# A change to a kernel

A Trainium2 kernel in raw Bass. Each change is traced through the code before it is run; then its result is given, and at the end why.

## The inputs

From the reference program:

~~~python
D_MODEL = 1024
BATCH = 1
SEQ = 256
DEPTH = 2
GRID_W = 64
CTX_LEN = 256
BLOCK = 128
EPS = 1e-6
ROPE_THETA = 10000.0
A_HEADS = 8
A_KV_HEADS = 2
A_HEAD_DIM = 128
A_Q = A_HEADS * A_HEAD_DIM
A_KV = A_KV_HEADS * A_HEAD_DIM
B_WIDTH = 512
B_CONV = 31
EVEN_IN = A_Q + 2 * A_KV + 2 * B_WIDTH
EVEN_OUT = A_Q + B_WIDTH
C_HEADS = 16
C_KV_HEADS = 2
C_HEAD_DIM = 64
C_WINDOW = 128
C_Q = C_HEADS * C_HEAD_DIM
C_KV = C_KV_HEADS * C_HEAD_DIM
D_INNER = 1024
D_HEAD_DIM = 64
D_HEADS = D_INNER // D_HEAD_DIM
D_STATE = 128
D_GROUPS = 2
D_CONV = 5
D_CHUNK = 128
D_XBC = D_INNER + 2 * D_GROUPS * D_STATE
ODD_CTX_LO = C_Q
ODD_CTX_HI = C_Q + 2 * C_KV + D_XBC + 2 * D_HEADS
ODD_IN = ODD_CTX_HI + D_INNER
ODD_OUT = C_Q + D_INNER
FFN_HIDDEN = -(-8 * D_MODEL // (3 * 256)) * 256
kernel_name = 'hybrid_prefix_diffusion_trunk'
~~~

The reference program's inputs, by name, type and shape:

~~~text
x: float32 [1, 256, 1024]
c: float32 [1, 1024]
ctx: float32 [1, 256, 1024]
c_ctx: float32 [1024]
mod_w: float32 [2, 1024, 6144]
mod_b: float32 [2, 6144]
norm1_g: float32 [2, 1024]
norm2_g: float32 [2, 1024]
ffn_w_in: float32 [2, 1024, 5632]
ffn_w_out: float32 [2, 2816, 1024]
ev_w_in: float32 [1, 1024, 2560]
ev_w_out: float32 [1, 1536, 1024]
ev_q_g: float32 [1, 128]
ev_k_g: float32 [1, 128]
ev_dw_w: float32 [1, 31, 512]
ev_dw_b: float32 [1, 512]
ev_cn_g: float32 [1, 512]
ev_cn_b: float32 [1, 512]
od_w_in: float32 [1, 1024, 3872]
od_w_out: float32 [1, 2048, 1024]
od_q_g: float32 [1, 64]
od_k_g: float32 [1, 64]
od_sink: float32 [1, 16]
od_conv_w: float32 [1, 5, 1536]
od_conv_b: float32 [1, 1536]
od_dt_bias: float32 [1, 2, 16]
od_A_log: float32 [1, 2, 16]
od_D: float32 [1, 16]
od_gnorm_g: float32 [1, 1024]
~~~

## The kernel

This version passes the check below. Parts that the changes do not touch are left out, as marked.

~~~python
import math
from contextlib import ExitStack
import numpy as np
import concourse.bass as bass
# ... lines 5 to 10 stand in the diff
P = 128
D = 1024
KD = D // P
LAT = 256
CTX = 256
T = LAT + CTX
TT = T // P
LT = LAT // P
# ... lines 19 to 25 left out
C_HEADS, C_HD, C_WINDOW = 16, 64, 128
# ... lines 27 to 91 left out
DWB, CNG, CNB, CVB, GNG, CVEC, AQG, AKG, CQG, CKG, CVW = 128, 132, 136, 140, 152, 160, 176, 177, 178, 179, 180
DWW = 240
VEC_N = 364
SH1, SC1, G1, SH2, SC2, G2 = 0, 8, 16, 24, 32, 40
class Chain:
    def __init__(self, eng, sem):
        self.eng, self.sem, self.n = eng, sem, 0
    def mark(self, ins):
        ins.then_inc(self.sem, 1)
        self.n += 1
        return self.n
    def need(self, count):
        self.eng.wait_ge(self.sem, count)
# ... lines 105 to 108 left out
def build_trunk(nc, a, out):
    with ExitStack() as ctx:
        def sem(name):
            return ctx.enter_context(nc.semaphore(name))
        def psum(name, shape):
            return ctx.enter_context(nc.psum_tensor(name, shape, F32))
# ... lines 115 to 118 left out
        def region(size):
            start = place[0]
            place[0] += (size + 31) // 32 * 32
            assert place[0] <= base + room, (place[0], base + room)
            return start
        def view(name, shape, offset, dtype=F32):
            return nc.alloc_sbuf_tensor_at(name, [P] + list(shape), dtype, offset=offset)
        r_x, r_h, r_big = region(KD * T * 4), region(2 * KD * T * 4), region(2 * 12 * T * 4)
        r_raw, r_split = region(RAW_SLOTS * 8192), region(4 * 8192)
        r_const, r_misc = region(CONST_N * 4), region(29632)
        X = view("X", [KD, T], r_x)
        Hhi = view("Hhi", [KD, T], r_h, F32R)
        Hlo = view("Hlo", [KD, T], r_h + KD * T * 4, F32R)
        hid_hi = view("hid_hi", [12, T], r_big, F32R)
        hid_lo = view("hid_lo", [12, T], r_big + 12 * T * 4, F32R)
        mixC_hi = view("mixC_hi", [16, LAT], r_big, F32R)
        mixC_lo = view("mixC_lo", [16, LAT], r_big + 16 * LAT * 4, F32R)
# ... lines 136 to 139 left out
        modc = view("modc", [512], region(2048))
        vec = view("vec", [VEC_N], region(VEC_N * 4))
        cvec = view("cvec", [KD, 32], region(1024))
        mod = view("mod", [DEPTH, 48, 2], region(768))
# ... lines 144 to 150 stand in the diff
        assert VEC_N == DWW + B_CONV * BT
        xin = view("xin", [TT, D], r_h)
        vrow = view("vrow", [3, P], r_big)
        x_rms = view("x_rms", [KD, T], r_h + KD * T * 4)
# ... lines 155 to 166 left out
        V = view("V", [TT, A_KV * A_HD], r_big + 8 * T * 4)
        Y = view("Y", [BT, T], r_big + 20 * T * 4)
        prob = view("prob", [3, T], r_h)
# ... lines 170 to 176 left out
        Q = view("Q", [KD, LAT], r_misc)
        Kc = view("Kc", [T], r_misc + 8192)
        K2 = view("K2", [2, T], r_misc + 10240)
        Vc = view("Vc", [TT, 2 * C_HD], r_misc + 14336)
# ... lines 181 to 184 left out
        dts = view("dts", [8, TT * 32], r_misc + 24576)
# ... lines 186 to 188 left out
        XC = view("XC", [10, T], r_xc)
        Cc = view("Cc", [S_GROUPS, LAT], r_xc + 10 * T * 4)
        HF = view("HF", [2, KD, T], r_h)
        XS = [HF[:, t // 2, 4 * (t % 2):4 * (t % 2) + 4, LAT:T] for t in range(TT)]
        XDT = [[HF[:, c, 4 * d:4 * d + 4, 0:LAT] for d in range(2)] for c in range(LT)]
        state = view("state", [4, 2, 512], r_big)
        Btok = view("Btok", [TT, S_GROUPS * S_STATE], r_big + 12288)
        XW = view("XW", [2, S_INNER], r_big + 16384)
# ... lines 197 to 204 stand in the diff
        CB = X[:, :, LAT:LAT + P]
        sqQ = [X[:, 2 * i:2 * i + 2, LAT:T] for i in range(2)]
        sqK = X[:, 4:6, LAT:T]
# ... lines 208 to 215 stand in the diff
        def cst(name, lo=0, hi=None, p0=0, p1=P):
            s, n = CONST_COLS[name]
            return const[p0:p1, s + lo:s + (n if hi is None else hi)]
# ... lines 219 to 226 stand in the diff
        S = {}
        def s(name):
            if name not in S:
                S[name] = sem(name)
            return S[name]
        raw_loaded = [s(f"raw_loaded{i}") for i in range(RAW_SLOTS)]
# ... lines 233 to 244 left out
        C_Q = C_HEADS * C_HD
        C_X = C_Q + 4 * C_HD
# ... lines 247 to 261 left out
        NW = lambda: sum(i[0] == "w" for i in stream)
# ... lines 263 to 275 left out
        C_OUT = NW()
# ... lines 277 to 313 left out
        def _(sp):
            for t in range(0, TT, LT):
                src = (a["x"] if t < LT else a["ctx"])[0]
                sp.dma_start(xin[:, t:t + LT, :], src.rearrange("(t p) d -> p t d", p=P)).then_inc(s("x_loaded"), 16)
# ... lines 318 to 381 left out
            sp.wait_ge(s("out_stored"), 16 * 2 * LT)
        def splitters(eng, kind):
            def split(w, it=None):
                r = w_raw[w]
                kt, cols = (8, BC) if it is not None else (stream[r][3], stream[r][5])
                n = kt * cols
                if kind == "hi":
                    eng.wait_ge(raw_loaded[r % RAW_SLOTS], at(16 * (r // RAW_SLOTS + 1), it, 16))
                    if w >= 2:
                        eng.wait_ge(block_done, at(w - 1, it, 4))
                    nc.scalar.activation(w_hi[:, w % 2, 0:n], raw[:, r % RAW_SLOTS, 0:n], ACT.Copy).then_inc(hi_split, 1)
                else:
                    eng.wait_ge(hi_split, at(w + 1, it, 4))
                    nc.vector.tensor_tensor(w_lo[:, w % 2, 0:n], raw[:, r % RAW_SLOTS, 0:n],
                                            w_hi[:, w % 2, 0:n].bitcast(F32), ALU.subtract).then_inc(lo_split, 1)
# ... lines 397 to 442 left out
        def _(pool):
            step = Chain(pool, s("pool_step"))
            nc.gpsimd.memset(U[:, :, :, :], 0.0).then_inc(s("pads_A"), 1)
            def norm_lo(n, t):
                for f in range(KD):
# ... lines 448 to 452 left out
                    nc.gpsimd.tensor_tensor(Hlo[:, f, 0:t], n_h[:, f % 4, 0:t], Hhi[:, f, 0:t].bitcast(F32),
                                            ALU.subtract).then_inc(s("h_lo"), 1)
# ... lines 455 to 489 left out
            pool.wait_ge(block_done, C_OUT)
# ... lines 491 to 506 left out
        def _(act):
            step = Chain(act, s("act_step"))
            split = splitters(act, "hi")
# ... lines 510 to 517 left out
            def square(n, f, t, updates=0):
# ... lines 519 to 522 left out
                A(n_sq[:, f % 2, 0:t], X[:, f, 0:t], ACT.Square).then_inc(s("sq_ready"), 1)
            for f in range(1, KD, 2):
                act.wait_ge(s("xT_done"), f + 1)
                A(X[:, f, :], acc[:, f % 4, :], ACT.Copy).then_inc(s("xT_act"), 1)
# ... lines 527 to 535 left out
            def norm(n, t, block):
                root(n, t)
                split(block)
                for f in range(KD):
                    act.wait_ge(s("h_ready"), KD * n + f + 1)
                    A(Hhi[:, f, 0:t], n_h[:, f % 4, 0:t], ACT.Copy).then_inc(s("h_hi"), 1)
            root(0, T)
            split(0)
            for f in range(KD):
                act.wait_ge(s("h_ready"), f + 1)
                A(Hhi[:, f, :], n_h[:, f % 4, :], ACT.Copy).then_inc(s("h_hi"), 1)
            nk = 0
            for n, (kind, _, _) in enumerate(blocksA):
# ... lines 549 to 552 left out
                if kind == "g":
                    A(sgate[:, 2 * n:2 * n + 2, :], acc[:, lo:lo + 2, :], ACT.Sigmoid).then_inc(read_act, 1)
                if kind in ("k", "q"):
# ... lines 556 to 561 left out
                    A(QK[:, 2 * nk:2 * nk + 2, :], acc[:, lo:lo + 2, :], ACT.Copy,
                      scale=vec[:, g0:g0 + 1]).then_inc(read_act, 1)
# ... lines 564 to 570 left out
            A(qsc[:, :, :], p5[:, 0:64].rearrange("p (t h) -> p t h", t=TT), ACT.Sqrt, scale=1.0 / A_HD,
              bias=epsc[:, 0:1]).then_inc(s("qsc_root"), 1)
            def attention(layer, units, O_hi, tile_units, pr, prT, nk_of, qcol, at_end, sink=None, between=None):
                n0 = layer * 32
                def out_hi(tile):
                    act.wait_ge(s("pv_done"), n0 + tile_units * (tile + 1))
                    w = tile_units * P if layer == 0 else LAT
                    A(O_hi[:, tile, 0:w], po[tile % 2][:, 0:w], ACT.Copy).then_inc(s("o_hi"), 1)
                def exp(u):
                    n = n0 + u
                    act.wait_ge(s("nb_ready"), n + 1)
                    if u >= 3:
                        act.wait_ge(s("pT_done"), n - 2)
                    c0, nkt = nk_of(u)
                    A(pr[:, u % 3, c0 * P:T], sbank[u % 3][:, c0 * P:T], ACT.Exp, scale=qcol(u),
                      bias=sm[:, u % 3, 1:2], accum_out=sm[:, u % 3, 2:3]).then_inc(s("exp_done"), 1)
                    if sink is not None:
                        A(sm[:, u % 3, 3:4], sink(u), ACT.Exp, bias=sm[:, u % 3, 1:2]).then_inc(s("sink_done"), 1)
                exp(0)
                for u in range(units):
                    if u + 1 < units:
                        exp(u + 1)
                    copy_T(u, n0 + u, nk_of, prT)
                    if u % tile_units == 1 and u > tile_units:
                        out_hi(u // tile_units - 1)
                    if between is not None:
                        between(u)
                at_end()
                out_hi(units // tile_units - 1)
            def copy_T(u, n, nk_of, prT):
# ... lines 601 to 604 left out
                A(prT[:, u % 2, 0:w], acc[:, 2 + u % 2, 0:w], ACT.Copy).then_inc(s("pT_copied"), 1)
# ... lines 606 to 611 left out
            def conv_activation():
                split(A_OUT + 1)
                act.wait_ge(s("var_mm"), BT)
                A(l_rt[:, :], pmod[:, :], ACT.Sqrt, scale=1.0 / B_WIDTH, bias=epsc[:, 0:1]).then_inc(s("lrt_ready"), 1)
                for n, i in enumerate(CONV_ORDER):
# ... lines 617 to 620 left out
                    step(A(yz[:, i % 2, :], yc[:, i, :], ACT.Silu, scale=vec[:, CNG + i:CNG + i + 1],
                           bias=vec[:, CNB + i:CNB + i + 1]))
                    A(hid_hi[:, 8 + i, :], yz[:, i % 2, :], ACT.Copy).then_inc(s("mixA_hi"), 1)
# ... lines 624 to 637 left out
            def ffn(l, t):
                w = FF[l][1]
                for half, nt in enumerate(HALF):
                    def gate(w, q, it, pair, per):
# ... lines 642 to 644 left out
                        A(f_gate[:, :, 0:t], acc[:, 0:2, 0:t], ACT.Silu).then_inc(read_act, 1)
                    def up(w, q, it, pair, per, hcol):
                        split(w + q + 2, it)
                        act.wait_ge(read_dve, at(FFN_READS[l][2 * half]["dve"] + pair + 1, it, per))
                        A(hcol, f_h[:, :, 0:t], ACT.Copy).then_inc(s("hid_hi_done"), 1)
# ... lines 650 to 655 left out
                    if nt % 4:
                        p_ = nt // 2 - 1
# ... lines 658 to 679 left out
            def xs_copy(k):
                act.wait_ge(s("xsT_done"), k + 1)
                A(xs_half(k), XS_BANK[k][:, :].rearrange("p (b n) -> p b n", b=2), ACT.Copy).then_inc(s("xs_act"), 1)
            for n, (kind, _, _) in enumerate(blocksC):
# ... lines 684 to 686 left out
                if n == 4:
# ... lines 688 to 691 left out
                    A(dts[:, 2, 0:32], ALOG, ACT.Exp).then_inc(s("spexp_ready"), 1)
# ... lines 693 to 704 left out
                if kind == "x":
# ... lines 706 to 716 left out
                    else:
                        A(XB[:, 10:12, 0, 2:2 + LAT], acc[:, lo:lo + 2, 0:LAT], ACT.Copy).then_inc(read_act, 1)
                elif kind == "dt":
                    A(dtT[0:32, :], acc[0:32, lo, :], ACT.Copy).then_inc(read_act, 1)
                elif kind == "kv":
                    step(A(sqK, acc[:, lo, :].rearrange("p (s t) -> p s t", s=2), ACT.Square))
                    step(A(Kc[:, :], acc[:, lo, :], ACT.Copy, scale=vec[:, CKG:CKG + 1]))
                    A(vT[:, :], acc[:, lo + 1, :], ACT.Copy).then_inc(read_act, 1)
                elif kind == "q":
# ... lines 726 to 730 left out
                    if nq == 0:
# ... lines 732 to 735 left out
                        A(Vc[:, :, :], pmod[:, :].rearrange("p (t n) -> p t n", t=TT), ACT.Copy).then_inc(s("v_ready"), 1)
# ... lines 737 to 742 left out
                elif kind == "z":
                    f = 2 * (n - 12)
                    A(Z[:, f:f + 2, :], acc[:, lo:lo + 2, 0:LAT], ACT.Silu).then_inc(read_act, 1)
            for k in range(4):
                act.wait_ge(s("xw_used"), (2, 2, 5, 5)[k])
                A(state[:, k // 2 * 2, k % 2, :], stbank[k // 2 * 4 + k % 2], ACT.Copy).then_inc(s("state_act"), 1)
            act.wait_ge(s("xw_used"), 6)
            def square_y(b):
                for f in (2 * b, 2 * b + 1):
# ... lines 752 to 754 left out
                    A(ysq[:, f % 2, :], XC[:, f, 0:LAT], ACT.Square).then_inc(s("ysq_ready"), 1)
            for k in range(16):
                act.wait_ge(s("seg_ready"), k + 1)
                A(seg[:, k % 4, :], seg[:, k % 4, :], ACT.Exp).then_inc(s("decay_ready"), 1)
                if k >= 4:
                    act.wait_ge(s("inter_mm"), k - 3)
                A(Cd[:, k % 4, :], RB[k % 3][:, :], ACT.Exp).then_inc(s("cexp_ready"), 1)
                if k % 4 == 1 and k > 4:
                    square_y(k // 4 - 1)
            square_y(3)
            act.wait_ge(s("qsc_copied"), 1)
# ... lines 766 to 779 stand in the diff
            act.wait_ge(s("oT_done1"), 4 * LT)
            A(otile[:, 1, 512:1024], OUT_BANK[1][1][:, :], ACT.Copy).then_inc(s("out_ready1"), 1)
        @block.vector
        def _(dve):
            step = Chain(dve, s("dve_step"))
            split = splitters(dve, "lo")
# ... lines 786 to 789 left out
            V_.tensor_copy(vec[:, :], p7[:, 0:VEC_N]).then_inc(s("vec_ready"), 1)
            for f in range(0, KD, 2):
                dve.wait_ge(s("xT_done"), f + 1)
                V_.tensor_copy(X[:, f, :], acc[:, f % 4, :]).then_inc(s("xT_dve"), 1)
            GROUPS = [(l, j) for l in range(DEPTH) for j in range(3)]
            def mod_copy(n):
                dve.wait_ge(mod_used, KD * (n + 1))
                V_.tensor_copy(modc[:, :], pmod[:, :]).then_inc(s("modc_ready"), 1)
            def mod_final(n):
                l, j = GROUPS[n]
                dve.wait_ge(s("modT_done"), n + 1)
                for v in range(2):
                    src = pmod[:, :].rearrange("p (b g c) -> p g b c", b=4, g=4)[:, :, :, v]
                    b0 = MODB + 48 * l + 16 * j
                    step(V_.tensor_tensor(mod[:, l, 16 * j:16 * j + 16, v].rearrange("p (g b) -> p g b", g=4), src,
                                          vec[:, b0:b0 + 16].rearrange("p (g b) -> p g b", g=4), ALU.add))
                norm_of = {0: (2 * l, SC1, N1G), 2: (2 * l + 1, SC2, N2G)}.get(j)
                if norm_of:
                    k, sc, g0 = norm_of
                    for v in range(2):
                        step(V_.scalar_tensor_tensor(out=gain[:, k, :, v], in0=mod[:, l, sc:sc + KD, v], scalar=1.0,
                                                     in1=vec[:, g0 + KD * l:g0 + KD * (l + 1)], op0=ALU.add,
                                                     op1=ALU.mult))
                V_.memset(ysum[:, 0:1], 0.0).then_inc(s("mod_ready"), 1)
            def scaled(f, t, o):
                return V_.tensor_tensor(o, X[:, f, 0:t], p6[:, 0:t], ALU.mult)
            def inverse_root(n, t):
                used = 32 * (t // P)
                dve.wait_ge(s("rt_ready"), n + 1)
                V_.reciprocal(n_rs[0:used, :], n_rt[0:used, :]).then_inc(s("rs_ready"), 1)
# ... lines 820 to 849 left out
            for f in range(2, KD + 2, 2):
# ... lines 851 to 854 left out
                V_.tensor_tensor(Hlo[:, f - 1, :], n_h[:, (f - 1) % 4, :], Hhi[:, f - 1, :].bitcast(F32),
                                 ALU.subtract).then_inc(s("h_lo_dve"), 1)
            def rope(out2, rot, tmp, cos, sin):
                step(V_.tensor_tensor(tmp, rot, sin, ALU.mult))
                step(V_.tensor_tensor(out2, out2, cos, ALU.mult))
                V_.tensor_tensor(out2, out2, tmp, ALU.add).then_inc(s("rope_done"), 1)
# ... lines 861 to 922 left out
            V_.tensor_copy(qrow[0:16, :], p7[0:16, :]).then_inc(s("qrow_ready"), 1)
# ... lines 924 to 929 left out
            V_.tensor_scalar(qsc[:, :, :], qsc[:, :, :], A_HD ** -0.5, None, ALU.mult).then_inc(s("qsc_ready"), 1)
            dve.wait_ge(s("qsc_ready"), 1)
            mod_final(1)
            def attention(layer, O_hi, O_lo, pr, nk_of, qcol, at_end, sink=None, between=None):
                n0 = 32 * layer
                def softmax_step(v, u):
                    if v is not None:
                        dve.wait_ge(s("s_done"), n0 + v + 1)
                        top = step.mark(V_.reduce_max(sm[:, v % 3, 0:1], sbank[v % 3][:, nk_of(v)[0] * P:T], AX.X))
                    if u is not None:
                        dve.wait_ge(s("exp_done"), n0 + u + 1)
                        total = sm[:, u % 3, 2:3]
                        if sink is not None:
                            dve.wait_ge(s("sink_done"), u + 1)
                            total = sm[:, u % 3, 6:7]
                            summed = step.mark(V_.tensor_tensor(total, sm[:, u % 3, 2:3], sm[:, u % 3, 3:4], ALU.add))
                    if v is not None and sink is not None:
                        step.need(top)
                        top = step.mark(V_.tensor_scalar(sm[:, v % 3, 5:6], sm[:, v % 3, 0:1], qcol(v), sink(v), ALU.mult,
                                                         ALU.max))
                    if u is not None:
                        if sink is not None:
                            step.need(summed)
                        inverse = step.mark(V_.reciprocal(sm[:, u % 3, 4:5], total))
                    if v is not None:
                        step.need(top)
                        if sink is not None:
                            ins = V_.tensor_scalar(sm[:, v % 3, 1:2], sm[:, v % 3, 5:6], -1.0, None, ALU.mult)
                        else:
                            ins = V_.tensor_scalar(sm[:, v % 3, 1:2], sm[:, v % 3, 0:1], qcol(v), -1.0, ALU.mult, ALU.mult)
                        ins.then_inc(s("nb_ready"), 1)
                    if u is not None:
                        step.need(inverse)
                        p_ = pr[:, u % 3, nk_of(u)[0] * P:T]
                        V_.tensor_scalar(p_, p_, sm[:, u % 3, 4:5], None, ALU.mult).then_inc(s("p_norm"), 1)
                def out_lo(tile):
                    dve.wait_ge(s("o_hi"), 8 * layer + tile + 1)
                    w = T if layer == 0 else LAT
                    V_.tensor_tensor(O_lo[:, tile, 0:w], po[tile % 2][:, 0:w], O_hi[:, tile, 0:w].bitcast(F32),
                                     ALU.subtract).then_inc(s("o_lo"), 1)
                softmax_step(0, None)
                softmax_step(1, None)
# ... lines 972 to 981 stand in the diff
                        out_lo(u // 4 - 1)
                    if between is not None:
                        between(u)
                at_end()
                out_lo(7)
            def conv_centre(u):
                for i in {21: (0, 1), 22: (2, 3)}.get(u, ()):
                    dve.wait_ge(s("mu_mm"), 1)
                    V_.scalar_tensor_tensor(out=yc[:, i, :], in0=pmod[:, :], scalar=-1.0 / B_WIDTH, in1=Y[:, i, :],
                                            op0=ALU.mult, op1=ALU.add).then_inc(s("yc_ready"), 1)
            def conv_norm():
                split(A_OUT + 1)
                dve.wait_ge(s("lrt_ready"), 1)
                step(V_.reciprocal(l_rt[:, :], l_rt[:, :]))
                for i in CONV_ORDER:
                    V_.tensor_tensor(yc[:, i, :], yc[:, i, :], l_rt[:, :], ALU.mult).then_inc(s("yn_ready"), 1)
                for n, i in enumerate(CONV_ORDER):
                    dve.wait_ge(s("mixA_hi"), n + 1)
                    V_.tensor_tensor(hid_lo[:, 8 + i, :], yz[:, i % 2, :], hid_hi[:, 8 + i, :].bitcast(F32),
                                     ALU.subtract).then_inc(s("mixA_lo"), 1)
            attention(0, hid_hi, hid_lo, prob, lambda u: (0, 4) if u % 4 < 2 else (2, 2),
                      lambda u: qsc[:, u % 4, u // 4:u // 4 + 1], conv_norm, between=conv_centre)
            def update(l, g0, pair, m, t, it=None):
                for i in range(2):
                    for v in range(t // LAT):
                        cols = slice(v * LAT, (v + 1) * LAT)
                        if it is None:
                            xs, gt = X[:, m + i, cols], mod[:, l, g0 + m + i, v:v + 1]
                        else:
                            xs = X[:, bass.ds(it * 4 + (m + i), 1), cols].rearrange("p a t -> p (a t)")
                            gt = mod[:, l, bass.ds(it * 4 + (g0 + m + i), 1), v:v + 1].rearrange("p a v -> p (a v)")
                        ins = V_.scalar_tensor_tensor(out=xs, in0=acc[:, 2 * pair + i, cols], scalar=gt, in1=xs,
                                                      op0=ALU.mult, op1=ALU.add)
                ins.then_inc(read_dve, 1)
            def out_projection(w, l, t, first=0):
                for n, (pair, _) in enumerate(OUT_ORDER[l]):
                    if n >= first:
                        split(w + n + 1)
                    if n in (2, 3, 5, 7):
                        dve.wait_ge(block_done, w + n + 1)
                        update(l, G1, pair % 2, 2 * pair, t)
# ... lines 1023 to 1028 stand in the diff
                for half, nt in enumerate(HALF):
                    R = FFN_READS[l][2 * half]
                    def up(w, q, it, pair, per, hi, lo):
                        split(w + q + 1, it)
                        dve.wait_ge(block_done, at(w + q + 1, it, 4))
                        dve.wait_ge(read_act, at(R["act"] + pair + 1, it, per))
                        V_.tensor_tensor(f_h[:, :, 0:t], acc[:, 2:4, 0:t], f_gate[:, :, 0:t], ALU.mult)\
                            .then_inc(read_dve, 1)
                        split(w + q + 2, it)
                        dve.wait_ge(s("hid_hi_done"), at(hid + pair + 1, it, per))
                        V_.tensor_tensor(lo, f_h[:, :, 0:t], hi.bitcast(F32), ALU.subtract).then_inc(s("hid_lo_done"), 1)
                        dve.wait_ge(s("hid_lo_done"), at(hid + pair + 1, it, per))
                    n_in = nt // 4
                    with dve.Fori(0, n_in) as it:
                        for p_ in range(2):
                            cols = bass.ds(it * 4 + 2 * p_, 2)
                            up(w, 2 * p_ + 1, it, p_, 2, hid_hi[:, cols, 0:t], hid_lo[:, cols, 0:t])
                    w += 4 * n_in
                    if nt % 4:
                        p_ = nt // 2 - 1
# ... lines 1049 to 1058 left out
                    else:
                        for q in range(8):
# ... lines 1061 to 1065 left out
                            if l == 1 and q == 6:
                                dve.wait_ge(s("oT_done0"), 4 * LT)
# ... lines 1068 to 1114 left out
            for n, (kind, _, _) in enumerate(blocksC):
                split(w + n + 1)
                if n == 13:
                    dve.wait_ge(s("aux_done"), 10)
                    V_.tensor_copy(qrowC, p7[0:16, 0:LAT]).then_inc(s("qrow_ready"), 1)
# ... lines 1120 to 1138 left out
                if n == 3:
                    dve.wait_ge(s("dtT_done"), 1)
                    dve.wait_ge(s("rows_loaded"), 64)
                    V_.tensor_tensor(dts[:, 0, :].rearrange("p (t h) -> p t h", t=TT),
                                     p7[:, 0:TT * 32].rearrange("p (t h) -> p t h", t=TT),
                                     DTB.unsqueeze(1).to_broadcast([P, TT, 32]), ALU.add).then_inc(s("dt_ready"), 1)
# ... lines 1145 to 1221 left out
            def gate_y(b):
                dve.wait_ge(s("intra_mm"), 4 * b + 4)
                dve.wait_ge(s("inter_mm"), 4 * b + 4)
                for i in range(2):
                    f = 2 * b + i
                    y = XC[:, f, 0:LAT]
                    step(V_.scalar_tensor_tensor(out=y, in0=y, scalar=Dcol[:, f:f + 1],
                                                 in1=acc[:, b, i * LAT:(i + 1) * LAT], op0=ALU.mult, op1=ALU.add))
# ... lines 1230 to 1232 left out
            for k in range(16):
# ... lines 1234 to 1236 left out
                sv = heads4(seg[:, k % 4, :])
                V_.tensor_tensor(sv, sv, CB[:, 4 * d + 2 * c + b // 2, :].unsqueeze(1).to_broadcast([P, 4, P]), ALU.mult)\
# ... lines 1239 to 1243 left out
                    segments(k + 2)
                if k % 4 == 0 and k:
                    gate_y(k // 4 - 1)
            gate_y(3)
# ... lines 1248 to 1272 stand in the diff
            ffn(1, LAT)
            dve.wait_ge(s("oT_done1"), 4 * LT)
            V_.tensor_copy(otile[:, 0, 512:1024], OUT_BANK[1][0][:, :]).then_inc(s("out_ready0"), 1)
        @block.tensor
        def _(pe):
            mm = nc.tensor.matmul
            ident = cst("ident")
            def T_(o, x, n=P):
                return nc.tensor.transpose(o, x, cst("ident", 0, n, 0, n))
            pe.wait_ge(s("const_loaded"), 16)
            pe.wait_ge(s("small_loaded"), 16 * (len(VECTORS) + 4))
            T_(p7[:, 0:128], vrow[:, 0, :])
            T_(p7[:, 128:240], vrow[0:112, 1, :], 112)
            T_(p7[:, 240:364], vrow[0:124, 2, :], 124).then_inc(s("vec_T"), 1)
            pe.wait_ge(s("x_loaded"), 32)
            for f in range(KD):
                if f >= 4:
                    pe.wait_ge(s("xT_act") if f % 2 else s("xT_dve"), (f - 4) // 2 + 1)
                for t in range(TT):
                    ins = T_(acc[:, f % 4, t * P:(t + 1) * P], xin[:, t, f * P:(f + 1) * P])
                ins.then_inc(s("xT_done"), 1)
            def mod_unit(m):
                n, k = m // KD, m % KD
                r = m_raw[m]
                pe.wait_ge(raw_loaded[r % RAW_SLOTS], 16 * (r // RAW_SLOTS + 1))
                if m == 0:
                    pe.wait_ge(s("cvec_ready"), 1)
                if k == 0 and n:
                    pe.wait_ge(s("mod_ready"), n)
                if k == 0 and n == 4:
                    pe.wait_ge(s("yrt_ready"), 1)
                for g in range(4):
                    ins = mm(pmod[32 * g:32 * g + 32, :], cvec[:, k, :], raw[:, r % RAW_SLOTS, g * 512:(g + 1) * 512],
                             start=(k == 0), stop=(k == KD - 1))
                ins.then_inc(mod_used, 1)
            def mod_T(n):
                pe.wait_ge(s("modc_ready"), n + 1)
                for b in range(4):
                    ins = T_(pmod[:, b * P:(b + 1) * P], modc[:, b * P:(b + 1) * P])
                ins.then_inc(s("modT_done"), 1)
# ... lines 1313 to 1405 left out
            def conv_sums(u):
# ... lines 1407 to 1413 left out
                for i in {23: (0, 1), 25: (2, 3)}.get(u, ()):
                    pe.wait_ge(s("yc_ready"), BT)
                    pe.wait_ge(s("yq_ready"), i + 1)
                    mm(pmod[:, :], cst("ones"), yq[:, i % 2, :], start=(i == 0), stop=(i == BT - 1)).then_inc(s("var_mm"), 1)
            def attention(layer, nk_of, scores, value, pr, prT, out_of):
                n0 = 32 * layer
                def S_(u):
                    if u >= 3:
                        pe.wait_ge(s("exp_done"), n0 + u - 2)
                    scores(u).then_inc(s("s_done"), 1)
                def turn(u):
                    pe.wait_ge(s("p_norm"), n0 + u + 1)
                    if u >= 2:
                        pe.wait_ge(s("pT_copied"), n0 + u - 1)
                    c0, nkt = nk_of(u)
                    for j in range(nkt):
                        ins = T_(acc[:, 2 + u % 2, j * P:(j + 1) * P], pr[:, u % 3, (c0 + j) * P:(c0 + j + 1) * P])
                    ins.then_inc(s("pT_done"), 1)
                def pv(u):
                    pe.wait_ge(s("pT_copied"), n0 + u + 1)
                    tile = u // 4
                    if u % 4 == 0 and tile >= 2:
                        pe.wait_ge(s("o_lo"), 8 * layer + tile - 1)
                    c0, nkt = nk_of(u)
                    for j in range(nkt):
                        ins = mm(out_of(u), value(u, c0 + j), prT[:, u % 2, j * P:(j + 1) * P], start=(j == 0),
                                 stop=(j == nkt - 1))
                    ins.then_inc(s("pv_done"), 1)
                S_(0)
                S_(1)
# ... lines 1444 to 1456 stand in the diff
                pv(31)
            def scoresA(u):
                h, t = u // 4, u % 4
                cols = slice(0, T) if t < LT else slice(LAT, T)
                return mm(sbank[u % 3][:, cols], QK[:, A_KV + h, t * P:(t + 1) * P], QK[:, h // 4, cols], start=True,
# ... lines 1462 to 1468 left out
            def out_block(l, n):
                w, kt, hi, lo, t, reads0, waits, norm = OUT[l]
                pair, part = OUT_ORDER[l][n]
                for sem_, count in waits.get(n, ()):
                    pe.wait_ge(sem_, count)
                if n in (4, 6):
                    pe.wait_ge(read_dve, reads0 + pair - 1)
                pe.wait_ge(lo_split, w + n + 1)
                w_h, w_l = split_block(w + n, kt)
                second = n in (2, 3, 5, 7)
                product([acc[:, 2 * (pair % 2) + m, 0:t] for m in range(2)], w_h, w_l,
                        lambda j: (hi[:, kt * part + j, 0:t], lo[:, kt * part + j, 0:t]), kt,
                        first=not second, last=second).then_inc(block_done, 1)
                square_sums(norm, n, t)
            OUT = ((A_OUT, 6, hid_hi, hid_lo, T, after_A_in["dve"],
# ... lines 1484 to 1490 stand in the diff
                      lambda u: po[(u // 4) % 2][:, (u % 4) * P:(u % 4 + 1) * P])
            for n in range(1, 8):
                out_block(0, n)
            def out_turn(half):
                for b in range(4):
# ... lines 1496 to 1498 left out
                    for c in range(LT):
                        T_(OUT_BANK[half][c][:, b * P:(b + 1) * P], X[:, f, c * P:(c + 1) * P])\
                            .then_inc(s(f"oT_done{half}"), 1)
            def ffn(l, t):
                w = FF[l][1]
                hid = sum(HALF) // 2 * l
                for half, nt in enumerate(HALF):
# ... lines 1506 to 1551 left out
            def auxC(m):
                if m == 0:
                    pe.wait_ge(read_act, C_READS[7][1])
                    mm(p5[:, :], cst("pair"), sqK, start=True, stop=True)
                    mm(p6[:, 0:LAT], cst("rotC"), Kc[:, 0:LAT], start=True, stop=True).then_inc(s("aux_done"), 1)
# ... lines 1557 to 1667 left out
            def decays(k):
# ... lines 1669 to 1671 left out
                mm(RB[k % 3][:, :], cst("ones"), rx[:, k % 4, :], start=True, stop=True).then_inc(s("R_mm"), 1)
# ... lines 1673 to 1682 left out
            for k in range(16):
# ... lines 1684 to 1690 left out
                for h in range(4):
                    ins = mm(outs[h], XDT[c][d][:, b, h * S_HD:(h + 1) * S_HD], seg[:, k % 4, h * P:(h + 1) * P],
                             start=(k % 4 == 0 and h < 2), stop=False, skip_group_check=True)
# ... lines 1694 to 1698 left out
                for h in range(4):
                    hh = 4 * (b % 2) + h
                    ins = mm(outs[h], state[:, st, b // 2, hh * S_HD:(hh + 1) * S_HD], Cd[:, k % 4, h * P:(h + 1) * P],
                             start=False, stop=(k % 4 == 3), skip_group_check=True)
                ins.then_inc(s("inter_mm"), 1)
                if k + 3 < 16:
                    decays(k + 3)
                if k % 4 == 2 and k > 4:
                    sum_y(k // 4 - 1)
            sum_y(3)
# ... lines 1709 to 1725 stand in the diff
            out_turn(1)
SEG = [(b, c, d) for b in range(4) for c, d in ((0, 0), (1, 0), (1, 1), (0, 1))]
SEG_STATE = {(0, 0): 0, (1, 0): 1, (1, 1): 2, (0, 1): 3}
XS_TILES = (2, 3, 0, 1)
# ... lines 1730 to 1735 left out
    (("after", 0, 0),), (("before", 1, 1),),
]
POOL_TAPS = 21
CONV_DVE = (BT - 1) * B_CONV - (B_CONV - POOL_TAPS) + 1
# ... lines 1740 to 1748 stand in the diff
def kernel(**inputs):
    import concourse.bacc as bacc
    from concourse.bass_utils import run_bass_kernel_spmd
    nc = bacc.Bacc("TRN2", target_bir_lowering=False, num_devices=1)
# ... lines 1753 to 1761 left out
~~~

## The check

Each version is built for the chip and then run in the instruction-level simulator with its race detector on. The run must end, and the outputs must be finite and agree with the reference within bounds. A version can fail by a data race, a semaphore race, a deadlock, NaN or inf, wrong values, a read of memory that it has not written, or a refusal by the build. The simulator fills memory that was never written with NaN and refuses most reads of bytes that still belong to an earlier tile.

## Change 1, to the kernel above

~~~diff
--- before.py
+++ after.py
@@ -5,6 +5,7 @@
 from concourse import mybir
 F32 = mybir.dt.float32
 F32R = mybir.dt.float32r
+BF16 = mybir.dt.bfloat16
 ALU = mybir.AluOpType
 ACT = mybir.ActivationFunctionType
 AX = mybir.AxisListType
@@ -144,7 +145,10 @@
         gain = view("gain", [4, KD, 2], region(256))
         rows = view("rows", [96], region(384))
         qsc = view("qsc", [TT, 16], region(256))
-        sm = view("sm", [3, 8], region(96))
+        r_sm = region(192)
+        sm, smC = view("sm", [3, 8], r_sm), view("smC", [3, 8, 2], r_sm)
+        identB = view("identB", [P], region(256), BF16)
+        maskB = view("maskB", [2, P], region(512), BF16)
         ysum = view("ysum", [4], region(32))
         epsc = view("epsc", [1], region(32))
         DTB, ALOG, DSK, SINK = rows[:, 0:32], rows[:, 32:64], rows[:, 64:80], rows[:, 80:96]
@@ -197,8 +201,8 @@
         Cd = view("Cd", [4, 512], r_big + 16384)
         Dcol = view("Dcol", [KD], region(32))
         ysq = view("ysq", [2, LAT], r_misc + 24576 + 512)
-        yrs = view("yrs", [LAT], r_h + 26624)
-        yN = view("yN", [2, LAT], r_h + 27648)
+        yN = view("yN", [KD, LAT], r_h + 20480)
+        yrs = view("yrs", [LAT], r_h + 28672)
         EX = view("EX", [12, 16], r_xc + 22528)
         PL = view("PL", [4, 16], r_xc + 22528 + 768)
         DW = view("DW", [6, 16], r_xc + 22528 + 1024)
@@ -208,8 +212,8 @@
         kroot = X[:, 6:8, LAT:T]
         qrowC = X[0:16, 4, LAT:T]
         ropeC = modc[:, :].rearrange("p (s t) -> p s t", s=2)
-        probC = view("probC", [3, T], r_h + 16384)
-        probTC = view("probTC", [2, T], r_h + 22528)
+        probC = view("probC", [3, 2, T], r_h)
+        probTC = view("probTC", [2, 2, T], r_h + 12288)
         f_gate = view("f_gate", [2, T], r_misc)
         f_h = view("f_h", [2, T], r_misc + 4096)
         otile = view("otile", [LT, D], r_h)
@@ -219,8 +223,8 @@
         acc = psum("acc", [P, 4, 512])
         pmod = psum("pmod", [P, 512])
         p5 = psum("p5", [P, 512])
-        p6 = psum("p6", [P, 512])
-        p7 = psum("p7", [P, 512])
+        p67 = psum("p67", [P, 2, 512])
+        p6, p7 = p67[:, 0, :], p67[:, 1, :]
         sbank = [acc[:, 0, :], acc[:, 1, :], p7[:, :]]
         po = [p5, p6]
         stbank = [acc[:, 0, :], acc[:, 1, :], acc[:, 2, :], acc[:, 3, :], p5[:, :], p6[:, :], pmod[:, :], p7[:, :]]
@@ -766,14 +770,38 @@
             A(qsc[:, 0:LT, :], qsc[:, 0:LT, :], ACT.Sqrt, scale=1.0 / C_HD, bias=epsc[:, 0:1]).then_inc(s("qsc_root"), 1)
             act.wait_ge(s("ssy_mm"), KD)
             A(yrs[:, :], pmod[:, 0:LAT], ACT.Sqrt, scale=1.0 / S_INNER, bias=epsc[:, 0:1]).then_inc(s("yrt_ready"), 1)
-            def gated_hi(u):
-                if 2 <= u < 2 + KD:
-                    act.wait_ge(s("yn_C"), u - 1)
-                    A(mixC_hi[:, 8 + u - 2, :], yN[:, u % 2, :], ACT.Copy).then_inc(s("mixC_hi_done"), 1)
-            attention(1, 32, mixC_hi, 4, probC, probTC, lambda u: (0, 4),
-                      lambda u: qsc[:, (u // 2) % 2, 2 * (u // 4) + u % 2:2 * (u // 4) + u % 2 + 1],
-                      lambda: split(C_OUT + 1), lambda u: SINK[:, 2 * (u // 4) + u % 2:2 * (u // 4) + u % 2 + 1],
-                      gated_hi)
+            def gated_hi(p):
+                if 1 <= p <= 4:
+                    for f in (2 * p - 2, 2 * p - 1):
+                        act.wait_ge(s("yn_C"), f + 1)
+                        A(mixC_hi[:, 8 + f, :], yN[:, f, :], ACT.Copy).then_inc(s("mixC_hi_done"), 1)
+            def exp_pair(p):
+                tile, t = p // 2, p % 2
+                act.wait_ge(s("nbC_ready"), p + 1)
+                if p >= 3:
+                    act.wait_ge(s("pTC_done"), p - 2)
+                for e in range(2):
+                    h = 2 * tile + e
+                    A(probC[:, p % 3, e, :], acc[:, 2 * (p % 2) + e, :], ACT.Exp, scale=qsc[:, t, h:h + 1],
+                      bias=smC[:, p % 3, 1, e:e + 1], accum_out=smC[:, p % 3, 2, e:e + 1]).then_inc(s("expC_done"), 1)
+                act.wait_ge(s("skC_ready"), p + 1)
+                A(smC[:, p % 3, 3, :], smC[:, p % 3, 7, :], ACT.Exp).then_inc(s("sinkC_done"), 1)
+            def out_hi_C(tile):
+                act.wait_ge(s("pvC_done"), 2 * tile + 2)
+                A(mixC_hi[:, tile, :], p5[:, 0:LAT], ACT.Copy).then_inc(s("o_hi"), 1)
+            exp_pair(0)
+            for p in range(PAIRS):
+                if p + 1 < PAIRS:
+                    exp_pair(p + 1)
+                act.wait_ge(s("pTC_done"), p + 1)
+                if p >= 2:
+                    act.wait_ge(s("pvC_done"), p - 1)
+                A(probTC[:, p % 2, :, :], p67[:, :, :], ACT.Copy).then_inc(s("pTC_copied"), 1)
+                if p % 2 == 0 and p:
+                    out_hi_C(p // 2 - 1)
+                gated_hi(p)
+            split(C_OUT + 1)
+            out_hi_C(KD - 1)
             out_projection(C_OUT, 3, LAT, after_C_in["dve"], 1)
             norm(3, LAT, FF[1][1] + 1)
             ffn(1, LAT)
@@ -972,10 +1000,10 @@
                 softmax_step(None, 0)
                 for u in range(32):
                     softmax_step(u + 2 if u + 2 < 32 else None, u + 1 if u + 1 < 32 else None)
-                    if u in MOD_TURN[layer]:
-                        mod_copy(2 + 2 * layer + MOD_TURN[layer].index(u))
-                    if u - 1 in MOD_TURN[layer]:
-                        mod_final(2 + 2 * layer + MOD_TURN[layer].index(u - 1))
+                    if u in MOD_TURN:
+                        mod_copy(2 + MOD_TURN.index(u))
+                    if u - 1 in MOD_TURN:
+                        mod_final(2 + MOD_TURN.index(u - 1))
                     if layer == 0:
                         conv_taps(3 if u % 4 >= 2 else 2)
                     if u % 4 == 1 and u > 4:
@@ -1023,6 +1051,8 @@
             out_projection(A_OUT, 0, T, 1)
             norm(1, T)
             split(FF[0][1] + 1)
+            V_.tensor_copy(identB[:, :], cst("ident")).then_inc(s("maskB_ready"), 1)
+            V_.tensor_copy(maskB[:, :, :], cst("mask").rearrange("p (t n) -> p t n", t=2)).then_inc(s("maskB_ready"), 1)
             def ffn(l, t):
                 w = FF[l][1]
                 hid = sum(HALF) // 2 * l
@@ -1248,25 +1278,66 @@
             dve.wait_ge(s("qsc_root"), 2)
             step(V_.reciprocal(qsc[:, 0:LT, :], qsc[:, 0:LT, :]))
             step(V_.tensor_scalar(qsc[:, 0:LT, :], qsc[:, 0:LT, :], C_HD ** -0.5, None, ALU.mult))
-            def gated_norm(u):
-                if u == 1:
+            def gated_norm(p):
+                if p == 0:
                     dve.wait_ge(s("yrt_ready"), 1)
                     step(V_.reciprocal(yrs[:, :], yrs[:, :]))
-                if 3 <= u < 3 + KD:
-                    f = u - 3
-                    dve.wait_ge(s("mixC_hi_done"), f + 1)
-                    V_.tensor_tensor(mixC_lo[:, 8 + f, :], yN[:, f % 2, :], mixC_hi[:, 8 + f, :].bitcast(F32),
-                                     ALU.subtract).then_inc(s("mixC_lo_done"), 1)
-                    dve.wait_ge(s("mixC_lo_done"), f + 1)
-                if 1 <= u < 1 + KD:
-                    f = u - 1
-                    V_.scalar_tensor_tensor(out=yN[:, f % 2, :], in0=XC[:, f, 0:LAT], scalar=vec[:, GNG + f:GNG + f + 1],
-                                            in1=yrs[:, :], op0=ALU.mult, op1=ALU.mult).then_inc(s("yn_C"), 1)
-                    dve.wait_ge(s("yn_C"), u)
-            attention(1, mixC_hi, mixC_lo, probC, lambda u: (0, 4),
-                      lambda u: qsc[:, (u // 2) % 2, 2 * (u // 4) + u % 2:2 * (u // 4) + u % 2 + 1],
-                      lambda: split(C_OUT + 1), lambda u: SINK[:, 2 * (u // 4) + u % 2:2 * (u // 4) + u % 2 + 1],
-                      gated_norm)
+                if p < 4:
+                    for f in (2 * p, 2 * p + 1):
+                        V_.scalar_tensor_tensor(out=yN[:, f, :], in0=XC[:, f, 0:LAT],
+                                                scalar=vec[:, GNG + f:GNG + f + 1], in1=yrs[:, :], op0=ALU.mult,
+                                                op1=ALU.mult).then_inc(s("yn_C"), 1)
+                if 2 <= p < 6:
+                    for f in (2 * p - 4, 2 * p - 3):
+                        dve.wait_ge(s("mixC_hi_done"), f + 1)
+                        V_.tensor_tensor(mixC_lo[:, 8 + f, :], yN[:, f, :], mixC_hi[:, 8 + f, :].bitcast(F32),
+                                         ALU.subtract).then_inc(s("mixC_lo_done"), 1)
+            def softmax_pairs(v, u):
+                if v is not None:
+                    tile, t, sv = v // 2, v % 2, smC[:, v % 3, :, :]
+                    heads2 = slice(2 * tile, 2 * tile + 2)
+                    dve.wait_ge(s("sC_done"), v + 1)
+                    top = step.mark(V_.reduce_max(sv[:, 0, :], acc[:, 2 * (v % 2):2 * (v % 2) + 2, :], AX.X))
+                if u is not None:
+                    su = smC[:, u % 3, :, :]
+                    dve.wait_ge(s("expC_done"), 2 * u + 2)
+                    dve.wait_ge(s("sinkC_done"), u + 1)
+                    summed = step.mark(V_.tensor_tensor(su[:, 6, :], su[:, 2, :], su[:, 3, :], ALU.add))
+                if v is not None:
+                    step.need(top)
+                    top = step.mark(V_.tensor_tensor(sv[:, 5, :], sv[:, 0, :], qsc[:, t, heads2], ALU.mult))
+                if u is not None:
+                    step.need(summed)
+                    inverse = step.mark(V_.reciprocal(su[:, 4, :], su[:, 6, :]))
+                if v is not None:
+                    step.need(top)
+                    top = step.mark(V_.tensor_tensor(sv[:, 5, :], sv[:, 5, :], SINK[:, heads2], ALU.max))
+                    step.need(top)
+                    V_.tensor_scalar(sv[:, 1, :], sv[:, 5, :], -1.0, None, ALU.mult).then_inc(s("nbC_ready"), 1)
+                    V_.scalar_tensor_tensor(out=sv[:, 7, :], in0=sv[:, 5, :], scalar=-1.0, in1=SINK[:, heads2],
+                                            op0=ALU.mult, op1=ALU.add).then_inc(s("skC_ready"), 1)
+                if u is not None:
+                    step.need(inverse)
+                    for e in range(2):
+                        p_ = probC[:, u % 3, e, :]
+                        V_.tensor_scalar(p_, p_, su[:, 4, e:e + 1], None, ALU.mult).then_inc(s("pC_norm"), 1)
+            def out_lo_C(tile):
+                dve.wait_ge(s("o_hi"), 8 + tile + 1)
+                V_.tensor_tensor(mixC_lo[:, tile, :], p5[:, 0:LAT], mixC_hi[:, tile, :].bitcast(F32), ALU.subtract)\
+                    .then_inc(s("o_lo"), 1)
+            softmax_pairs(0, None)
+            softmax_pairs(1, 0)
+            for p in range(PAIRS):
+                softmax_pairs(p + 2 if p + 2 < PAIRS else None, p + 1 if p + 1 < PAIRS else None)
+                if p in MOD_TURN_C:
+                    mod_copy(4 + MOD_TURN_C.index(p))
+                if p - 1 in MOD_TURN_C:
+                    mod_final(4 + MOD_TURN_C.index(p - 1))
+                if p % 2 == 0 and p:
+                    out_lo_C(p // 2 - 1)
+                gated_norm(p)
+            split(C_OUT + 1)
+            out_lo_C(KD - 1)
             out_projection(C_OUT, 1, LAT, 1)
             norm(3, LAT)
             split(FF[1][1] + 1)
@@ -1444,13 +1515,13 @@
                 for u in range(32):
                     if u + 2 < 32:
                         S_(u + 2)
-                    if u in MOD_STEPS[layer]:
-                        mod_unit(KD * (2 + 2 * layer) + MOD_STEPS[layer][u])
+                    if u in MOD_STEPS:
+                        mod_unit(KD * 2 + MOD_STEPS[u])
                     turn(u)
                     if u:
                         pv(u - 1)
-                    if u in MOD_TURN[layer]:
-                        mod_T(2 + 2 * layer + MOD_TURN[layer].index(u))
+                    if u in MOD_TURN:
+                        mod_T(2 + MOD_TURN.index(u))
                     if layer == 0:
                         conv_sums(u)
                 out_block(layer, 0)
@@ -1484,7 +1555,7 @@
                     {0: ((s("exp_done"), 32), (s("o_lo"), 6)), 1: ((s("pT_copied"), 32),),
                      2: ((s("o_lo"), 8), (s("mixA_lo"), 4))}, 1),
                    (C_OUT, 8, mixC_hi, mixC_lo, LAT, after_C_in["dve"],
-                    {0: ((s("exp_done"), 64), (s("mixC_lo_done"), 8)), 1: ((s("pT_copied"), 64),),
+                    {0: ((s("expC_done"), 2 * PAIRS - 2), (s("mixC_lo_done"), 8)), 1: ((s("expC_done"), 2 * PAIRS),),
                      2: ((s("o_lo"), 16),)}, 3))
             attention(0, lambda u: (0, 4) if u % 4 < 2 else (2, 2), scoresA,
                       lambda u, j: V[:, j, (u // 16) * P:(u // 16 + 1) * P], prob, probT,
@@ -1709,17 +1780,53 @@
             pe.wait_ge(s("k2_ready"), 1)
             pe.wait_ge(s("yg_ready"), KD)
             pe.wait_ge(s("cexp_ready"), 16)
-            def scoresC(u):
-                tile, t, e = u // 4, (u // 2) % 2, u % 2
-                rows_ = slice(64 * e, 64 * e + 64)
-                mm(sbank[u % 3], Q[rows_, tile, t * P:(t + 1) * P], K2[rows_, tile // 4, :], start=True, stop=False,
-                   skip_group_check=True)
+            pe.wait_ge(s("maskB_ready"), 2)
+            def scores_pair(p):
+                tile, t = p // 2, p % 2
+                if p >= 2:
+                    pe.wait_ge(s("expC_done"), 2 * p - 2)
+                for e in range(2):
+                    rows_ = slice(64 * e, 64 * e + 64)
+                    mm(acc[:, 2 * (p % 2) + e, :], Q[rows_, tile, t * P:(t + 1) * P], K2[rows_, tile // 4, :],
+                       start=True, stop=False, skip_group_check=True)
                 o = 1 - t
-                return mm(sbank[u % 3][:, o * P:(o + 1) * P], ident, cst("mask", t * P, (t + 1) * P), start=False,
-                          stop=True, skip_group_check=True)
-            attention(1, lambda u: (0, 4), scoresC, lambda u, j: Vc[:, j, (u // 16) * C_HD:(u // 16 + 1) * C_HD], probC,
-                      probTC, lambda u: po[(u // 4) % 2][64 * (u % 2):64 * (u % 2) + 64,
-                                                       ((u // 2) % 2) * P:((u // 2) % 2 + 1) * P])
+                for e in range(2):
+                    ins = mm(acc[:, 2 * (p % 2) + e, o * P:(o + 1) * P], identB[:, :], maskB[:, t, :], start=False,
+                             stop=True, skip_group_check=True)
+                ins.then_inc(s("sC_done"), 1)
+            def turn_pair(p):
+                pe.wait_ge(s("pC_norm"), 2 * p + 2)
+                if p:
+                    pe.wait_ge(s("pTC_copied"), p)
+                for e in range(2):
+                    for j in range(TT):
+                        ins = T_(p67[:, e, j * P:(j + 1) * P], probC[:, p % 3, e, j * P:(j + 1) * P])
+                ins.then_inc(s("pTC_done"), 1)
+            def pv_pair(p):
+                tile, t = p // 2, p % 2
+                pe.wait_ge(s("pTC_copied"), p + 1)
+                if t == 0 and tile:
+                    pe.wait_ge(s("o_lo"), 8 + tile)
+                for j in range(TT):
+                    for e in range(2):
+                        ins = mm(p5[64 * e:64 * e + 64, t * P:(t + 1) * P],
+                                 Vc[:, j, tile // 4 * C_HD:(tile // 4 + 1) * C_HD], probTC[:, p % 2, e, j * P:(j + 1) * P],
+                                 start=(j == 0), stop=(j == TT - 1))
+                ins.then_inc(s("pvC_done"), 1)
+            scores_pair(0)
+            scores_pair(1)
+            for p in range(PAIRS):
+                if p + 2 < PAIRS:
+                    scores_pair(p + 2)
+                for k in MOD_STEPS_C.get(p, ()):
+                    mod_unit(KD * 4 + k)
+                turn_pair(p)
+                if p:
+                    pv_pair(p - 1)
+                if p in MOD_TURN_C:
+                    mod_T(4 + MOD_TURN_C.index(p))
+            out_block(1, 0)
+            pv_pair(PAIRS - 1)
             for n in range(1, 8):
                 out_block(1, n)
             ffn(1, LAT)
@@ -1740,9 +1847,12 @@
 OUT_ORDER = ([(0, 0), (1, 0), (0, 1), (1, 1), (2, 0), (2, 1), (3, 0), (3, 1)],
              [(0, 1), (1, 1), (0, 0), (1, 0), (2, 1), (2, 0), (3, 1), (3, 0)])
 CONV_ORDER = (2, 3, 0, 1)
-MOD_STEPS = ({**{u: u for u in range(8)}, **{u: u - 2 for u in range(10, 18)}},
-             {16 * g + u: 8 * g + k for g in range(2) for k, u in enumerate((1, 2, 4, 6, 8, 10, 12, 13))})
-MOD_TURN = ((8, 18), (14, 30))
+MOD_STEPS = {**{u: u for u in range(8)}, **{u: u - 2 for u in range(10, 18)}}
+MOD_TURN = (8, 18)
+PAIRS = C_HEADS * LT // 2
+MOD_STEPS_C = {8 * g + p: [8 * g + k for k in ks] for g in range(2)
+               for p, ks in enumerate(((0,), (1, 2), (3,), (4, 5), (6,), (7,)))}
+MOD_TURN_C = (6, 14)
 INPUTS = ["x", "c", "ctx", "c_ctx", "mod_w", "mod_b", "norm1_g", "norm2_g", "ffn_w_in", "ffn_w_out", "ev_w_in",
           "ev_w_out", "ev_q_g", "ev_k_g", "ev_dw_w", "ev_dw_b", "ev_cn_g", "ev_cn_b", "od_w_in", "od_w_out",
           "od_q_g", "od_k_g", "od_sink", "od_conv_w", "od_conv_b", "od_dt_bias", "od_A_log", "od_D", "od_gnorm_g"]
~~~

### Trace

1. The diff in order.
- `BF16` is named.
- `r_sm = region(192)` carries `sm` and `smC`; `identB` (256 B) and `maskB` (512 B) are new.
- `yN` becomes [8,256] at r_h+20480, and `yrs` moves to r_h+28672.
- `probC` becomes [3,2,T] at r_h, and `probTC` [2,2,T] at r_h+12288.
- `p6` and `p7` become slices of `p67`.
- ACT gets `gated_hi`, `exp_pair`, `out_hi_C` and a pair loop.
- DVE's layer-0 turns lose their layer index, and it casts `identB` and `maskB`.
- DVE gets `gated_norm`, `softmax_pairs` and `out_lo_C`.
- PE gets `scores_pair`, `turn_pair` and `pv_pair`; the `OUT[1]` waits change.
- `MOD_STEPS`, `MOD_TURN` and `PAIRS` are redefined or added.

2. Space in r_h. The region is 2*8*512*4 = 32768 B. `probC` is 0..12288, `probTC` 12288..20480, `yN` 20480..28672, `yrs` 28672..29696: disjoint and inside. Elsewhere growth is 96+256+512 = 864 B. `RAW_SLOTS` and `room` are left out, so no total can be formed.

3. Does `probC` now overwrite live data in HF[0] (XDT, XS)? PE reads XDT inside `for k in range(16)`, before `sum_y(3)` and the scores. The first ACT write of `probC` waits `nbC_ready` 1, which follows `sC_done` 1 on a later matmul; the Trainium skill says matmuls complete in program order. `yrs` waits `ssy_mm` KD, likewise behind the scan, and `yN` follows `yrt_ready`. Closed for the printed readers.

4. PSUM. acc 4 + pmod + p5 + p67 2 = 8 banks, as before. `p67[:, 0, :]` is [P,512], and the printed uses slice it as before. Does the first `turn_pair` hit old readers of p6/p7? It waits `pC_norm` 2, which lies behind everything earlier on DVE and, through `expC_done`, on ACT. Before scoring, PE also waits `cexp_ready` 16 and `yg_ready` KD, which cover RB and acc.

5. Scores. p=0 uses acc 0,1; p=1 uses 2,3; p=2 waits `expC_done` 2, both exps of pair 0; p=15 waits 28, pairs 0..13. DVE's max precedes the exps through `nbC_ready`. The two 64-row matmuls are different row tiles but write different banks (2*(p%2)+e), so the row-tile collision does not arise.

6. Mask operands. `identB` and `maskB` are both bf16, cast by DVE with two increments of `maskB_ready`; PE waits for 2 before scoring. DVE's read of the identity columns of `const` lies behind `vec_T`, behind PE's `const_loaded`. The mask matmul has start=False over columns whose bits the score matmul set, so it adds. A large negative mask survives bf16 rounding in effect; its value is left out, but only a value at the fp32 extreme would round to inf. Identity entries are exact.

7. Softmax pair. `reduce_max` of [P,2,512] along X gives [P,2] into row 0. Row 5 = max*qsc after `need(top)`, then max with SINK after another need, then rows 1 and 7 after a third. ACT waits `nbC_ready` for row 1 and `skC_ready` for row 7. Row 7 is sink-m, and its Exp matches the old sink term. Row 2 is read after `expC_done` 2u+2, row 3 after `sinkC_done` u+1, row 6 after `need(summed)`, row 4 after `need(inverse)`. Head index 2*tile+e and t match old u = 4*tile+2*t+e.

8. Slots of `smC` and `probC`, modulo 3. For pair 3 in slot 0, DVE already waited `expC_done` 2 and `sinkC_done` 1, so ACT's reads of rows 1 and 7 of pair 0 are over. ACT writing `probC` for p=3 waits `pTC_done` 1, the transposes of pair 0. ACT's rows 2 and 3 for pair 3 follow `nbC_ready` 4, after DVE completed `summed` for pair 0. Nothing is left open.

9. Transposes and copies. `turn_pair(1)` waits `pTC_copied` 1, so p67 is read out. The ACT copy at p=2 writes `probTC` slot 0 after `pvC_done` 1. ACT reads both banks, and PE's next write to them waits for that copy.

10. Is interleaving e inside j in `pv_pair` harmful, as two open groups in p5 with start at j=0? e=0 writes partitions 0-63 and e=1 64-127. The Trainium skill (PSUM) says the zero region is the bank by the quadrants written, and groups in different quadrants are independent. The t=1 start clears t=0's bits but not its data, and t=0 is finished. For the simulator's group check, `mod_unit` keeps four groups open across partitions of pmod the same way without the skip flag.

11. p5 is now single. `pv_pair(2)` waits `o_lo` 9 = `out_lo_C(0)`, at DVE p=2, after `o_hi` 9 at ACT p=2, after `pvC_done` 2, from PE p=2. PE p=2 needs `expC_done` 6 (ACT p=1), `pC_norm` 6 (DVE p=1) and `pTC_copied` 2 (ACT p=1). No cycle. Last: `pv_pair(14)` at PE p=15 waits `o_lo` 15, tile 6 at DVE p=14; tile 7 comes after the loops, following `pvC_done` 16.

12. Start-up. DVE `softmax_pairs(1, 0)` waits `sC_done` 2, already issued, and `expC_done` 2 from `exp_pair(0)`, needing `nbC_ready` 1. Then `softmax_pairs(2, 1)` needs scores of 2 (`expC_done` 2) and exps of 1 (`nbC_ready` 2). Progress holds.

13. Gated path. DVE p=0..3 writes yN[0..7]; ACT p=1..4 copies f=2p-2, 2p-1 after `yn_C` f+1; DVE p=2..5 subtracts after `mixC_hi_done` f+1, which also implies completion of its own yN write. The removed self-waits guarded two-slot reuse, and eight slots remove the reuse. `mixC_lo_done` reaches 8.

14. Modulation. PE units: p=0:32, p=1:33,34, p=2:35, p=3:36,37, p=4:38, p=5:39; then 40..47 at p=8..13. `mod_copy(4)` at DVE p=6 waits `mod_used` 40, `mod_T(4)` at PE p=6, `mod_final(4)` at DVE p=7. Unit 40 at p=8 waits `mod_ready` 5, given. Group 5 ends at p=14 and 15. Unit 32 waits `yrt_ready`, protecting pmod. Load order across these units is the same as before; SP's lines are left out.

15. Output projection. `PAIRS` = 16. Block 0 uses acc 0,1 and waits `expC_done` 30, covering pair 14; block 1 uses acc 2,3 and waits 32. Block 2 reads tiles 0..7 after `o_lo` 16 (8+8). Block 0 needs `lo_split` C_OUT+1, independent of `split(C_OUT + 1)` at the end, so the late `pv_pair(15)` cannot block it.

16. Weighing: the waits on the new semaphores close on printed lines. The riskiest new access is the reuse of the single p5 by `pv_pair(2)`, closed by `pe.wait_ge(s("o_lo"), 8 + tile)`. Residual risk lies in omitted lines: the space limit and r_h views. The forecast is that the run ends with matching outputs.

Verdict before the run: it passes the check (chance of passing: 85 in 100).

### Result

The version passed the check. It also gave the right result on a Trainium2 chip.

## Why change 1 passed

A near version failed with a data race:

~~~text
PsumBankConflict: PSUM bank conflict (core 0): Activation READ(p5) and the earlier PE WRITE(p5) both use PSUM bank 5, partitions 0-31, and nothing orders them: the earlier instruction is PE instruction #4040 and engine Activation is only synchronized with PE instructions through #4033.
Prior Instruction I-8508 :  PE Matmult out=[dt.float32@p5_set+256:[[512, 64], [1, 128]]] in=[dt.float32@probTC_123_set+384:[[2048, 128], [1, 128]], dt.float32@Vc_101_set+384:[[512, 128], [1, 64]]] start_tensor_calc=False stop_tensor_calc=True tile_size=(128, 64) tile_position=(0, 0) 
[cut]
~~~

From that version to this one:

~~~diff
--- before.py
+++ after.py
@@ -228,5 +228,4 @@
         sbank = [acc[:, 0, :], acc[:, 1, :], p7[:, :]]
         po = [p5, p6]
-        poC = [p5[:, 0:LAT], p5[:, LAT:2 * LAT]]
         stbank = [acc[:, 0, :], acc[:, 1, :], acc[:, 2, :], acc[:, 3, :], p5[:, :], p6[:, :], pmod[:, :], p7[:, :]]
         S = {}
@@ -790,5 +789,5 @@
             def out_hi_C(tile):
                 act.wait_ge(s("pvC_done"), 2 * tile + 2)
-                A(mixC_hi[:, tile, :], poC[tile % 2], ACT.Copy).then_inc(s("o_hi"), 1)
+                A(mixC_hi[:, tile, :], p5[:, 0:LAT], ACT.Copy).then_inc(s("o_hi"), 1)
             exp_pair(0)
             for p in range(PAIRS):
@@ -799,5 +798,5 @@
                     act.wait_ge(s("pvC_done"), p - 1)
                 A(probTC[:, p % 2, :, :], p67[:, :, :], ACT.Copy).then_inc(s("pTC_copied"), 1)
-                if p % 2 == 1 and p > 1:
+                if p % 2 == 0 and p:
                     out_hi_C(p // 2 - 1)
                 gated_hi(p)
@@ -1325,5 +1324,5 @@
             def out_lo_C(tile):
                 dve.wait_ge(s("o_hi"), 8 + tile + 1)
-                V_.tensor_tensor(mixC_lo[:, tile, :], poC[tile % 2], mixC_hi[:, tile, :].bitcast(F32), ALU.subtract)\
+                V_.tensor_tensor(mixC_lo[:, tile, :], p5[:, 0:LAT], mixC_hi[:, tile, :].bitcast(F32), ALU.subtract)\
                     .then_inc(s("o_lo"), 1)
             softmax_pairs(0, None)
@@ -1335,5 +1334,5 @@
                 if p - 1 in MOD_TURN_C:
                     mod_final(4 + MOD_TURN_C.index(p - 1))
-                if p % 2 == 1 and p > 1:
+                if p % 2 == 0 and p:
                     out_lo_C(p // 2 - 1)
                 gated_norm(p)
@@ -1807,9 +1806,9 @@
                 tile, t = p // 2, p % 2
                 pe.wait_ge(s("pTC_copied"), p + 1)
-                if t == 0 and tile >= 2:
-                    pe.wait_ge(s("o_lo"), 8 + tile - 1)
+                if t == 0 and tile:
+                    pe.wait_ge(s("o_lo"), 8 + tile)
                 for j in range(TT):
                     for e in range(2):
-                        ins = mm(poC[tile % 2][64 * e:64 * e + 64, t * P:(t + 1) * P],
+                        ins = mm(p5[64 * e:64 * e + 64, t * P:(t + 1) * P],
                                  Vc[:, j, tile // 4 * C_HD:(tile // 4 + 1) * C_HD], probTC[:, p % 2, e, j * P:(j + 1) * P],
                                  start=(j == 0), stop=(j == TT - 1))
~~~

The riskiest place is `p5`: PE writes each tile's products there, and ACT and DVE must both have read a tile before PE writes the next one. The kept order is `if t == 0 and tile:` with `pe.wait_ge(s("o_lo"), 8 + tile)`. For pair 2 this needs `o_lo` 9, so `out_lo_C(0)` is complete. That step itself waited for `o_hi` 9, so ACT's read is over too.

The near version gave alternate tiles separate column halves, `poC`, and waited only from `tile >= 2`, one tile later. Its halves share one PSUM bank. The message names ACT's read of `p5` against a PE write at `p5_set+256`, with probTC and Vc offsets 384. Those offsets fit an even pair of an odd tile, j=3, e=0: likely pair 2, or pair 6 by the same offsets. That version read tile 0 at ACT p=3, where nothing ordered it with PE's writes for tile 1.

The rule comes from the message and from the Trainium skill (PSUM): two engines on one bank and quadrant collide even at disjoint columns. No chip run of the near version is shown; by that page it would raise `PSUM_COLLISION` if the accesses overlapped.

With the evacuation at `if p % 2 == 0 and p:` the stricter wait makes no cycle: `out_lo_C(0)` at DVE p=2 needs nothing from PE later than `pv_pair(1)`, issued at PE p=2, and `pv_pair(2)` comes at PE p=3.

The trace in hindsight. The forecast was right. Step 11 decided it: `o_lo` 9 before `pv_pair(2)`, 15 before `pv_pair(14)`, and the p=2 dependencies recount without a cycle.

Step 2 left the space total open, step 3 covered only printed readers, step 6 took the mask's value as unseen, and step 14 assumed the load order without SP's lines. The pass settles the build's space limit and, for the simulator, the group check on interleaved halves raised in step 10; the correct chip run shows the bf16 mask and those halves giving right results there.

To carry over. When a change moves double-buffered PSUM outputs into one bank, check that the writer waits for every other engine's read of that bank, because separate column halves do not separate the accesses. Then check that the evacuation is issued early enough for that stricter wait to be met.
